# A change to a kernel

A Trainium2 kernel in raw Bass. Each change is traced through the code before it is run; then its result is given, and at the end why.

## The inputs

From the reference program:

~~~python
D_MODEL = 1024
BATCH = 1
SEQ = 512
DEPTH = 2
EPS = 1e-6
ROPE_BASE = 10000.0
MASK_VALUE = -1e30
LOG_FLOOR = 1e-20
HG_HEADS = 4
HG_DK = 128
HG_DV = 128
HG_WIDTH = HG_HEADS * HG_DV
HG_CHUNK = 64
MLA_HEADS = 8
MLA_D_NOPE = 64
MLA_D_ROPE = 32
MLA_D_V = 64
MLA_D_C = 256
MLA_D_CQ = 768
MLA_WIDTH = MLA_HEADS * MLA_D_V
MLA_Q_BLOCK = 128
RET_HEADS = 4
RET_DK = 64
RET_DV = 128
RET_WIDTH = RET_HEADS * RET_DV
RET_CHUNK = 128
IN_SIZES = (
    HG_HEADS * HG_DK, HG_HEADS * HG_DK, HG_WIDTH, HG_WIDTH,
    MLA_D_CQ, MLA_D_C, MLA_D_ROPE, MLA_WIDTH,
    RET_HEADS * RET_DK, RET_HEADS * RET_DK, RET_WIDTH, RET_WIDTH,
    D_MODEL, D_MODEL, D_MODEL,
)
D_IN = sum(IN_SIZES)
kernel_name = "hybrid_hgrn2_mla_retention_block"
_drawn_inputs = setup_inputs
def setup_inputs(seed: int = 0) -> dict:
    key = jax.random.key(seed)
    ks = jax.random.split(key, 20)
    f32 = jnp.float32
    def nrm(k, shape, fan_in):
        return jax.random.normal(k, shape, f32) * (fan_in ** -0.5)
    def gain(k, shape):
        return 1.0 + 0.01 * jax.random.normal(k, shape, f32)
    return {
        "x": jax.random.normal(ks[0], (BATCH, SEQ, D_MODEL), f32),
        "c": jax.random.normal(ks[1], (BATCH, D_MODEL), f32),
        "positions": jnp.broadcast_to(jnp.arange(SEQ, dtype=jnp.int32), (BATCH, SEQ)),
        "norm_g": gain(ks[2], (DEPTH, D_MODEL)),
        "w_mod": 0.5 * nrm(ks[3], (DEPTH, D_MODEL, 3 * D_MODEL), D_MODEL),
        "b_mod": 0.01 * jax.random.normal(ks[4], (DEPTH, 3 * D_MODEL), f32),
        "w_in": nrm(ks[5], (DEPTH, D_MODEL, D_IN), D_MODEL),
        "hg_lb_logits": 0.5 * jax.random.normal(ks[6], (DEPTH, HG_HEADS * HG_DK), f32),
        "hg_onorm_g": gain(ks[7], (DEPTH, HG_DV)),
        "mla_g_cq": gain(ks[8], (DEPTH, MLA_D_CQ)),
        "mla_w_uq": nrm(ks[9], (DEPTH, MLA_D_CQ, MLA_HEADS * (MLA_D_NOPE + MLA_D_ROPE)), MLA_D_CQ),
        "mla_g_ckv": gain(ks[10], (DEPTH, MLA_D_C)),
        "mla_w_ukv": nrm(ks[11], (DEPTH, MLA_D_C, MLA_HEADS * (MLA_D_NOPE + MLA_D_V)), MLA_D_C),
        "w_pa": nrm(ks[12], (DEPTH, HG_WIDTH, D_MODEL), HG_WIDTH),
        "w_pb": nrm(ks[13], (DEPTH, MLA_WIDTH, D_MODEL), MLA_WIDTH),
        "w_pc": nrm(ks[14], (DEPTH, RET_WIDTH, D_MODEL), RET_WIDTH),
        "w_out": nrm(ks[15], (DEPTH, D_MODEL, D_MODEL), D_MODEL),
        "final_g": gain(ks[16], (D_MODEL,)),
    }
def setup_inputs(seed=0):
    import zlib
    import numpy as np
    out = dict(_drawn_inputs(seed))
    spreads = {}
    factors = {'norm_g': 8.0,
     'b_mod': 5.592,
     'hg_lb_logits': 8.0,
     'hg_onorm_g': 8.0,
     'mla_g_cq': 8.0,
     'mla_w_uq': 2.892,
     'mla_g_ckv': 8.0,
     'final_g': 5.726}
    for name, (base, spread) in spreads.items():
        noise = np.random.default_rng([zlib.crc32(name.encode()), seed]).standard_normal(out[name].shape)
        drawn = base * np.exp(spread * noise) if base else spread * noise
        out[name] = __import__('jax').numpy.asarray(drawn.astype(out[name].dtype))
    for name, factor in factors.items():
        out[name] = (out[name] * factor).astype(out[name].dtype)
    return out
~~~

## The kernel

This version passes the check below. Parts that the changes do not touch are left out, as marked.

~~~python
from contextlib import ExitStack
import concourse.bass as bass
import numpy as np
from concourse import mybir
F32 = mybir.dt.float32
F32R = mybir.dt.float32r
BF16 = mybir.dt.bfloat16
I32 = mybir.dt.int32
U32 = mybir.dt.uint32
ACT = mybir.ActivationFunctionType
ALU = mybir.AluOpType
AX = mybir.AxisListType
P = 128
D_MODEL, SEQ, DEPTH = 1024, 512, 2
DT = D_MODEL // P
CH = SEQ // P
# ... lines 17 to 19 left out
CQT, CKT = D_CQ // P, D_C // P
# ... lines 21 to 25 left out
assert np.exp(SIG_MIN) > LOG_FLOOR
ROUND = 12582912.0
PI_BELOW = 3.1415925
# ... lines 29 to 34 stand in the diff
BASE = 4
OFF = {}
_at = 0
# ... lines 38 to 51 left out
    kind = item[0]
    if kind in ("pa", "pb", "pc"):
# ... lines 54 to 72 left out
    made = [0] * len(BATCH)
# ... lines 74 to 108 left out
        for kind, steps in zip(("f", "q", "i", "g"), hg_first(h)):
# ... lines 110 to 198 left out
        kind = s[0]
# ... lines 200 to 216 left out
        elif kind in ("hg_pv", "ret_pv"):
            use("o", (kind, s[1]))
        elif kind in ("hg_out", "ret_out", "cq_norm", "ckv_norm"):
# ... lines 220 to 258 left out
USES, BANK_USES = zip(*[build_uses(layer) for layer in range(DEPTH)])
# ... lines 260 to 298 left out
N_CST = _at
# ... lines 300 to 320 left out
class Counter:
    def __init__(self, layer, per_layer):
        self.layer, self.per_layer = layer, per_layer
# ... lines 324 to 326 left out
    def at(self, sem, k):
        self.asked[id(sem)] = max(k, self.asked.get(id(sem), 0))
        return sum(self.per_layer[id(sem)][:self.layer]) + k
    def new(self, sem, k):
        return self.asked.get(id(sem), 0) < k
# ... lines 332 to 334 left out
    def made(self, sem):
        self.own[id(sem)] = self.own.get(id(sem), 0) + 1
        return self.at(sem, self.own[id(sem)])
def build(nc, x_t, positions, cst, decay, params_cur, params_nxt, w_stream, w_mod, w_mod_first, out_t):
    ctx = ExitStack()
    with ctx:
        def sb(name, shape, dt=F32):
            return ctx.enter_context(nc.sbuf_tensor(name, shape, dt))
        def sem(name):
            return ctx.enter_context(nc.semaphore(name))
        KB = 1024
        h_hi = sb("h_hi", [P, DT, SEQ], F32R)
# ... lines 347 to 355 left out
        cs = sb("cs", [P, N_CST])
# ... lines 357 to 360 left out
        rstd = sb("rstd", [P, SEQ])
        gate_x, gate_t = sb("gate_x", [P, 2, SEQ]), sb("gate_t", [P, 2, SEQ])
        t1, t2, y_t = sb("t1", [P, SEQ]), sb("t2", [P, SEQ]), sb("y_t", [P, SEQ])
        sq_sum = sb("sq_sum", [P, SEQ])
# ... lines 365 to 370 left out
        def at(name, offset, shape, dt=F32):
            return nc.alloc_sbuf_tensor_at(name, shape, dt, offset=arena + offset)
# ... lines 373 to 393 left out
        sq_t = at("sq_t", 98 * KB, [P, SEQ])
# ... lines 395 to 411 left out
        lb_t, lb_e = at("lb_t", 94 * KB, [P, HG_HEADS]), at("lb_e", 95 * KB, [P, DEPTH, HG_HEADS])
        cond_t, scale_b = at("cond_t", 92 * KB, [P, DT]), at("scale_b", 93 * KB, [P, DT])
        pos_i = at("pos_i", 72 * KB, [P, SEQ], I32)
# ... lines 415 to 421 stand in the diff
        def pc(name):
            a, b = CUR[name]
# ... lines 424 to 436 left out
        ident, ones, eps, one = c("ident"), c("ones"), c("eps"), c("one")
        bank = {n: ctx.enter_context(nc.psum_tensor("ps_" + n, [P, SEQ], F32)) for n in BANKS}
        per_layer = {}
        def signal(name):
            s = sem(name)
# ... lines 442 to 444 left out
        free = {n: signal("free_" + n) for n in BANKS}
        raw_in = [sem(f"raw_in{i}") for i in range(RING)]
        extra_in = [sem(f"extra_in{i}") for i in range(len(EXTRA))]
# ... lines 448 to 454 stand in the diff
        gate_sig, silu_done, sigma_ready = (signal(n) for n in ("gate_sig", "silu_done", "sigma_ready"))
        hz_ln, hz_u, k_built, log_f = (signal(n) for n in ("hz_ln", "hz_u", "k_built", "log_f"))
# ... lines 457 to 462 left out
        x_sq, x_sum = signal("x_sq"), signal("x_sum")
        cur_in, nxt_in, lb_d_ready, lb_e_ready = (signal(n) for n in ("cur_in", "nxt_in", "lb_d_ready", "lb_e_ready"))
# ... lines 465 to 473 stand in the diff
        def weights(layer, i):
            if layer == 0 and i in EXTRA:
                n = EXTRA.index(i)
# ... lines 477 to 481 left out
        def _(sp):
            def load(layer, i):
                n = elements_of(ITEMS[i])
                src = w_stream[layer, ITEM_BASE[i]:ITEM_BASE[i] + P * n].rearrange("(p n) -> p n", p=P)
                if layer == 0 and i in EXTRA:
                    sp.dma_start(raw_extra[:, EXTRA.index(i), 0:n], src).then_inc(extra_in[EXTRA.index(i)], 16)
                    return
                r = RING_AT[layer, i]
                if r >= RING:
                    before_layer, before = RING_ITEMS[r - RING]
                    sp.wait_ge(w_lo_ready, before_layer * N_ITEMS + before + 1)
                sp.dma_start(raw[:, r % RING, 0:n], src).then_inc(raw_in[r % RING], 16)
            sp.dma_start(cs[:, 0:N_EARLY], cst[:, 0:N_EARLY]).then_inc(early_in, 16)
            for j in range(0, DT, 2):
                sp.dma_start(x[:, j:j + 2, :], x_t[:, j:j + 2, :]).then_inc(x_in[j // 2], 16)
            for j in range(DT):
                if j >= MOD_RING:
                    sp.wait_ge(pro_mod_sum, j - MOD_RING + 1)
                sp.dma_start(pro_w[:, j % MOD_RING, :, :], w_mod_first[j]).then_inc(pro_in[j % MOD_RING], 16)
                if j < len(BATCH):
                    load(0, j)
            sp.dma_start(cs[:, N_EARLY:], cst[:, N_EARLY:]).then_inc(const_in, 16)
            sp.wait_ge(tables, 1)
            for q in range(0, P, RET_DK // 2):
                half = slice(q, q + RET_DK // 2)
                sp.dma_start(sin_ret[half, :], trig[0:RET_DK // 2, :]).then_inc(tables_in, 16)
                sp.dma_start(cos_ret[half, :], trig[RET_DK // 2:RET_DK, :]).then_inc(tables_in, 16)
            for q in range(0, P, ROPE // 2):
                first = P - ROPE // 2 if q % (2 * ROPE) < ROPE else P - ROPE
                sp.dma_start(sin_mla[q:q + ROPE // 2, :], trig[first:first + ROPE // 2, :]).then_inc(tables_in, 16)
            for layer in range(DEPTH):
                for i in range(len(BATCH) if layer == 0 else 0, N_ITEMS):
                    load(layer, i)
                    if layer == 0 and i == len(BATCH) + RING:
# ... lines 516 to 523 stand in the diff
        def _(pool):
            low = pro_squares[:DT // 2]
            for j in range(1, DT // 2):
                pool.wait_ge(pro_sq, j + 1)
                nc.gpsimd.tensor_tensor(low[0], low[0], low[j], ALU.add).then_inc(pro_low, 1)
                pool.wait_ge(pro_low, j)
            for layer in range(DEPTH):
                e = Counter(layer, per_layer)
                for i, it in enumerate(ITEMS):
                    n = elements_of(it)
                    whole, hi, lo = weights(layer, i)
                    pool.wait_ge(w_hi_ready, e.at(w_hi_ready, i + 1))
                    for a in range(0, n, P):
# ... lines 537 to 542 stand in the diff
            for layer in range(DEPTH):
                e = Counter(layer, per_layer)
                def take(key):
                    b, k = USES[layer][key]
                    if k > 0:
                        if e.new(free[b], k):
                            pe.wait_ge(free[b], e.at(free[b], k))
                    return bank[b]
                def done(ins, key):
                    ins.then_inc(full[e.bank_of(key)], 1)
                def moving(kind, t, k):
                    if kind == "pa":
                        if e.new(y_ready, k + 1):
                            pe.wait_ge(y_ready, e.at(y_ready, k + 1))
                        return y_hi[:, k, :], y_lo[:, k, :]
                    if kind == "pb":
                        if e.new(y_ready, CH + k + 1):
                            pe.wait_ge(y_ready, e.at(y_ready, CH + k + 1))
                        return y_hi[:, k, :], y_lo[:, k, :]
                    if kind == "pc":
                        if e.new(y_ready, 2 * CH + k + 1):
                            pe.wait_ge(y_ready, e.at(y_ready, 2 * CH + k + 1))
                        return yc_hi[:, k, :], yc_lo[:, k, :]
                    if kind in ("mq", "mr") and t == 0:
                        if e.new(cqn_ready, k + 1):
                            pe.wait_ge(cqn_ready, e.at(cqn_ready, k + 1))
                        return cq_hi[:, k, :], cq_lo[:, k, :]
                    if kind in ("mq", "mv"):
                        if e.new(cqn_ready, CQT + k + 1):
                            pe.wait_ge(cqn_ready, e.at(cqn_ready, CQT + k + 1))
                        return ckv_hi[:, k, :], ckv_lo[:, k, :]
                    if kind == "wo":
                        if e.new(mg_ready, k + 1):
                            pe.wait_ge(mg_ready, e.at(mg_ready, k + 1))
                        return mg_hi[:, k, :], mg_lo[:, k, :]
                    if e.new(h_ready, k + 1):
                        pe.wait_ge(h_ready, e.at(h_ready, k + 1))
                    return h_hi[:, k, :], h_lo[:, k, :]
                def first_step(i, k):
# ... lines 582 to 593 stand in the diff
                    behind = 3
                    for step in range(DT + behind):
# ... lines 596 to 598 left out
                def mod_columns(j):
# ... lines 600 to 604 left out
                    for what, dst in enumerate(columns_of):
# ... lines 606 to 608 left out
                        last = nc.tensor.matmul(dst, pro_acc[:, j % 2, what * P:(what + 1) * P], ones[:, 0:1],
                                                start=False, stop=True)
                    last.then_inc(pro_mod_sum, 1)
                def fill(n):
                    for _ in range(n):
                        nc.tensor.matmul(bank["st1"][:], ones, x[:, 0, :], start=True, stop=True)
                def first_batch():
                    dst = take(("ssq",))
                    pe.wait_ge(x_in[0], 16)
                    fill(FILL[0])
                    pe.wait_ge(pro_low, DT // 2 - 1)
                    nc.tensor.matmul(dst[:], ones, pro_squares[0], start=True, stop=False)
                    fill(FILL[1])
                    pe.wait_ge(pro_high, DT // 2 - 1)
                    done(nc.tensor.matmul(dst[:], ones, pro_squares[DT // 2], start=False, stop=True), ("ssq",))
# ... lines 624 to 636 left out
                def item(it):
                    i = ITEM_AT[it]
                    pe.wait_ge(w_lo_ready, e.at(w_lo_ready, i + 1))
                    _, w_h, w_l = weights(layer, i)
                    for t, (nk, m, first, step) in enumerate(tiles_of(it)):
                        dst = take((it, t))
                        for k in range(nk):
                            hi, lo = moving(it[0], t, k)
                            a = first + k * step
                            wh, wl = w_h[:, a:a + m], w_l[:, a:a + m]
                            nc.tensor.matmul(dst[0:m, :], wh, hi, start=(k == 0), stop=False)
                            nc.tensor.matmul(dst[0:m, :], wh, lo, start=False, stop=False)
                            last = nc.tensor.matmul(dst[0:m, :], wl, hi, start=False, stop=(k == nk - 1))
                        done(last, (it, t))
                def values_item(it):
                    i = ITEM_AT[it]
                    pe.wait_ge(w_lo_ready, e.at(w_lo_ready, i + 1))
                    _, w_h, w_l = weights(layer, i)
                    for t in range(CH):
                        dst = take((it, t))
                        r = slice(t * P, (t + 1) * P)
                        for k in range(CKT):
                            hi, lo = moving("mv", 0, k)
                            wh, wl = w_h[:, k * CH * P:(k + 1) * CH * P], w_l[:, k * CH * P:(k + 1) * CH * P]
                            nc.tensor.matmul(dst[:], hi[:, r], wh, start=(k == 0), stop=False)
                            nc.tensor.matmul(dst[:], hi[:, r], wl, start=False, stop=False)
                            last = nc.tensor.matmul(dst[:], lo[:, r], wh, start=False, stop=(k == CKT - 1))
                        done(last, (it, t))
                def retention_values(j):
                    i = ITEM_AT[("rv", j)]
                    pe.wait_ge(w_lo_ready, e.at(w_lo_ready, i + 1))
                    _, w_h, w_l = weights(layer, i)
                    for k in range(DT // CH * j, DT // CH * (j + 1)):
                        a = k % (DT // CH) * CH * P
                        wh, wl = w_h[:, a:a + CH * P], w_l[:, a:a + CH * P]
                        for t in range(CH):
                            dst = take(("rv", t)) if k == 0 else bank[e.bank_of(("rv", t))]
                            r = slice(t * P, (t + 1) * P)
                            nc.tensor.matmul(dst[:], h_hi[:, k, r], wh, start=(k == 0), stop=False)
                            nc.tensor.matmul(dst[:], h_hi[:, k, r], wl, start=False, stop=False)
                            last = nc.tensor.matmul(dst[:], h_lo[:, k, r], wh, start=False, stop=(k == DT - 1))
                            if k == DT - 1:
                                done(last, ("rv", t))
                    if j < CH - 1:
                        last.then_inc(rv_read, 1)
                def transposes(key, src):
                    dst = take(key)
# ... lines 684 to 689 stand in the diff
                def weighted_values(key, values, weights):
                    dst = take(key)
                    for k in range(CH):
                        last = nc.tensor.matmul(dst[:, k * P:], values(k), weights[:, k, k * P:],
                                                start=(k == 0), stop=(k == CH - 1))
                    done(last, key)
                for s in SCHEDULE[layer]:
                    kind = s[0]
# ... lines 698 to 705 stand in the diff
                        if ITEM_AT[s[1:]] == 0:
                            first_items()
# ... lines 708 to 716 left out
                    elif kind == "mm" and s[2] < 6:
                        h, n = s[1:]
                        pe.wait_ge(x_built, e.at(x_built, 7 * h + n + 1))
                        dst = take(("lv", h, n))
                        left, right = (hg_x[:, n % 2, :], hg_x[:, n % 2, :]) if n < 5 else (hg_x[:, 0, :], hg_x[:, 1, :])
                        for k in range(CH):
                            r = slice(k * P, (k + 1) * P)
                            if n < 5:
                                late = right[:, r].rearrange("p (b s m) -> p b s m", s=2, m=LEVELS[n])[:, :, 1, :]
                                last = nc.tensor.matmul(dst[:, k * P // 2:(k + 1) * P // 2], left[:, r], late, start=True, stop=True)
                            else:
                                last = nc.tensor.matmul(dst[:, r], left[:, r], right[:, r], start=True, stop=True)
                        done(last, ("lv", h, n))
                    elif kind == "mm":
                        h = s[1]
                        pe.wait_ge(x_built, e.at(x_built, 7 * h + 7))
                        d0 = take(("cross0", h))
# ... lines 734 to 769 left out
                    elif kind == "mla_t":
                        h, qi = s[1:]
                        pe.wait_ge(free[e.bank_of(("mla_s", h, qi))], e.use(free, ("mla_s", h, qi)))
                        dst = take(s)
                        for k in range(qi + 1):
                            last = nc.tensor.transpose(dst[:, k * P:(k + 1) * P], mla_p[:, qi % 2, k * P:(k + 1) * P], ident)
                        done(last, s)
# ... lines 777 to 782 left out
                    elif kind == "ret_s":
                        h, k = s[1:]
                        if e.new(ret_qk_ready, 4):
                            pe.wait_ge(ret_qk_ready, e.at(ret_qk_ready, 4))
                        r = slice(RET_DK * (h % 2), RET_DK * (h % 2) + RET_DK)
                        dst = take(s)
                        done(nc.tensor.matmul(dst[:, 0:SEQ - k * P], ret_k[r, h // 2, k * P:(k + 1) * P],
# ... lines 790 to 796 left out
                    elif kind == "mod_sum":
                        pe.wait_ge(mod_done, e.at(mod_done, (s[1] + 1) * DT))
                        dst = take(s)
                        for j in range(MOD_W // P):
# ... lines 801 to 808 stand in the diff
            act.dma_start(pos_i[:], positions[0:1, :].to_broadcast([P, SEQ])).then_inc(pos_in, 16)
            act.dma_start(nxt[:], params_nxt[DEPTH]).then_inc(par_in, 16)
            act.dma_start(cur[:], params_cur[0]).then_inc(cur_in, 16)
            act.wait_ge(early_in, 16)
            A(cond_t[:], c("c"), ACT.Exp, scale=-1.0).then_inc(cond_e, 1)
            act.wait_ge(lb_d_ready, 1)
            A(lb_e[:], lb_e[:], ACT.Exp).then_inc(lb_e_ready, 1)
            for j in range(DT):
                act.wait_ge(x_in[j // 2], 16)
                A(pro_squares[j], x[:, j, :], ACT.Square).then_inc(pro_sq, 1)
            for layer in range(DEPTH):
                e = Counter(layer, per_layer)
                gated = []
                def split(i):
# ... lines 823 to 825 left out
                    whole, hi, _ = weights(layer, i)
                    if layer == 0 and i in EXTRA:
                        act.wait_ge(extra_in[EXTRA.index(i)], 16)
# ... lines 829 to 838 left out
                    A(hi[:, 0:n], whole[:, 0:n], ACT.Copy).then_inc(w_hi_ready, 1)
                def rsqrt_of(key, width):
                    act.wait_ge(full[e.bank_of(key)], e.use(full, key))
                    src = bank[e.bank_of(key)]
                    A(rstd[:], src[:], ACT.Ln, scale=1.0 / width, bias=eps).then_inc(free[e.bank_of(key)], 1)
                    act.wait_ge(free[e.bank_of(key)], e.use(free, key))
                    A(rstd[:], rstd[:], ACT.Exp, scale=-0.5).then_inc(rstd_ready, 1)
                def gate(it):
# ... lines 847 to 855 left out
                    A(t_n, x_n, ACT.Exp, scale=-1.0).then_inc(act_link, 1)
# ... lines 857 to 859 left out
                    if it[0] in MERGES:
# ... lines 861 to 867 left out
                        A((sigma if mixer else sigma_a)[:, j % 3, :], t_n, ACT.Exp, scale=-1.0).then_inc(sigma_ready, 1)
                    else:
                        A(t_n, t_n, ACT.Exp, scale=-1.0).then_inc(gate_sig, 1)
                def copy_out(key, dst, src=None):
                    act.wait_ge(full[e.bank_of(key)], e.use(full, key))
                    src = bank[e.bank_of(key)] if src is None else src
                    A(dst, src[:], ACT.Copy).then_inc(free[e.bank_of(key)], 1)
                def item(it):
# ... lines 876 to 880 left out
                    if kind == "f":
                        act.wait_ge(free[e.bank_of((it, 0))], e.use(free, (it, 0)))
                        A(hz_b[:], hz_a[:], ACT.Exp, scale=-1.0).then_inc(act_link, 1)
# ... lines 884 to 886 left out
                        A(hz_c[:], hz_b[:], ACT.Exp, scale=-1.0).then_inc(act_link, 1)
                        act.wait_ge(act_link, e.made(act_link))
                        A(hz_c[:], hz_c[:], ACT.Ln, scale=one_lb[:, j:j + 1], bias=lb[:, j:j + 1]).then_inc(log_f, 1)
# ... lines 890 to 892 left out
                    elif kind in ("cq", "ckv"):
# ... lines 894 to 898 left out
                        A(sq_t[:], src[:], ACT.Square).then_inc(cq_sq, 1)
# ... lines 900 to 904 left out
                    elif kind == "mq":
# ... lines 906 to 910 left out
                        A(mla_q[0:NOPE, 0, :], src[0:NOPE, :], ACT.Copy, scale=MLA_SCALE)
# ... lines 912 to 914 left out
                        A(mla_q[NOPE:P, 1, :], src[NOPE:P, :], ACT.Copy, scale=MLA_SCALE).then_inc(free[e.bank_of((it, 0))], 1)
                    elif kind == "mr":
                        if j:
                            act.wait_ge(q_ready, e.at(q_ready, 2 * j))
                        copy_out((it, 0), sq_sum[:])
# ... lines 920 to 928 left out
                    elif kind == "pc":
                        for m in (2 * j, 2 * j + 1):
                            act.wait_ge(mg_t, e.at(mg_t, m + 1))
                            A(mg_hi[:, m, :], merged[:, m, :], ACT.Copy).then_inc(mg_hi_ready, 1)
                    elif kind == "wo":
                        act.wait_ge(free[e.bank_of((it, 0))], e.use(free, (it, 0)))
# ... lines 935 to 940 stand in the diff
                if layer:
                    split(0)
                    split(1)
                for s in MIXERS_FIRST[layer]:
                    kind = s[0]
                    if kind == "norm" and layer == 0:
                        rsqrt_of(("ssq",), D_MODEL)
# ... lines 948 to 957 left out
                    elif kind == "norm":
                        rsqrt_of(("ssq",), D_MODEL)
# ... lines 960 to 965 left out
                        A(lb_e[:], lb_e[:], ACT.Exp).then_inc(lb_e_ready, 1)
# ... lines 967 to 970 left out
                    elif kind == "hz" and s[2] == 1:
                        h = s[1]
                        act.wait_ge(hz_u, e.at(hz_u, h + 1))
                        A(hz_a[:], hz_a[:], ACT.Exp, scale=-1.0).then_inc(act_link, 1)
                        act.wait_ge(act_link, e.made(act_link))
                        A(hg_k[:, h % 2, :], hz_a[:], ACT.Copy, scale=one_lb[:, h:h + 1]).then_inc(k_built, 1)
# ... lines 977 to 980 left out
                    elif kind == "ex":
                        h, n = s[1:]
                        act.wait_ge(d_ready, e.at(d_ready, 7 * h + n + 1))
                        if n < 5:
                            A(hg_e[:, n % 2, :], hg_e[:, n % 2, :], ACT.Exp).then_inc(e_ready, 1)
                        elif n == 5:
                            act.wait_ge(x_built, e.at(x_built, 7 * h + 5))
                            A(hg_e[:, 0, :], hg_e[:, 1, :], ACT.Exp, scale=-1.0).then_inc(act_link, 1)
                            act.wait_ge(act_link, e.made(act_link))
                            A(hg_e[:, 1, :], hg_e[:, 1, :], ACT.Exp).then_inc(e_ready, 1)
                        else:
# ... lines 992 to 994 left out
                            A(hg_e6[:, 1, :], b[:, P:], ACT.Exp).then_inc(e_ready, 1)
# ... lines 996 to 1012 left out
                    elif kind in ("hg_out", "ret_out"):
# ... lines 1014 to 1017 left out
                        A((y_hi if kind == "hg_out" else yc_hi)[:, s[1], :], y_t[:], ACT.Copy).then_inc(y_hi_ready, 1)
                    elif kind in NORM_TILES:
# ... lines 1020 to 1022 left out
                        for j in NORM_TILES[kind]:
                            act.wait_ge(cqn_t, e.at(cqn_t, n0 + j + 1))
                            A(his[:, j, :], raws[:, j, :], ACT.Copy).then_inc(cqn_hi, 1)
                    elif kind == "mla_s":
# ... lines 1027 to 1034 left out
                        A(mla_p[:, qi % 2, 0:w], src[:, 0:w], ACT.Exp, bias=neg_max[:, qi:qi + 1]).then_inc(free[e.bank_of(s)], 1)
# ... lines 1036 to 1043 left out
                    elif kind == "mla_rs":
# ... lines 1045 to 1049 left out
                        A(rstd[own, :], src[other, :], ACT.Ln).then_inc(act_link, 1)
                        act.wait_ge(act_link, e.made(act_link))
                        A(rstd[own, :], rstd[own, :], ACT.Exp, scale=-1.0).then_inc(rstd_ready, 1)
                    elif kind == "mla_y" and s[1] % 2 == 1:
# ... lines 1054 to 1057 left out
                        A(y_hi[:, pair, :], y_t[:], ACT.Copy).then_inc(y_hi_ready, 1)
# ... lines 1059 to 1062 left out
                                act.wait_ge(mod_done, e.at(mod_done, n - 1))
                            act.dma_start(mod_w[:, n % 2, :], w_mod[MOD_BASE[layer] + n]).then_inc(mod_in[n % 2], 16)
                assert e.own[id(act_link)] == PER_LAYER[layer]["act_link"], e.own[id(act_link)]
# ... lines 1066 to 1072 stand in the diff
            links = [0]
            def link(ins):
                links[0] += 1
                ins.then_inc(pro_link, 1)
# ... lines 1077 to 1084 stand in the diff
                def ret_rope(key, dst):
                    dve.wait_ge(full[e.bank_of(key)], e.use(full, key))
# ... lines 1087 to 1089 left out
                    for a in range(0, P, half):
                        first = a % RET_DK == 0
                        b = slice(a + half, a + RET_DK) if first else slice(a - half, a)
                        last = V.scalar_tensor_tensor(t2[a:a + half, :], ps[b, :], -1.0 if first else 1.0, sin_ret[b, :],
                                                      ALU.mult, ALU.mult)
                    last.then_inc(free[e.bank_of(key)], 1)
# ... lines 1096 to 1098 left out
                def mla_rope(t, blocks):
                    if 0 in blocks:
                        V.tensor_tensor(t1[:], t[:], trig[:], ALU.mult)
                    for n in blocks:
                        a = slice(n * ROPE, (n + 1) * ROPE)
                        b = slice((n ^ 1) * ROPE, ((n ^ 1) + 1) * ROPE)
                        last = V.tensor_tensor(t2[a, :], t[b, :], sin_mla[b, :], ALU.mult)
                    return last
# ... lines 1107 to 1129 left out
                def item(it):
# ... lines 1131 to 1146 left out
                    elif kind in ("cq", "ckv"):
# ... lines 1148 to 1150 left out
                        if j == 0:
                            V.tensor_copy(total, sq_t[:]).then_inc(cq_sum, 1)
                            dve.wait_ge(cq_sum, e.made(cq_sum))
                        else:
                            V.tensor_tensor(total, total, sq_t[:], ALU.add).then_inc(cq_sum, 1)
                            dve.wait_ge(cq_sum, e.made(cq_sum))
                    elif kind in ("pa", "pb", "pc"):
                        mixer = "abc".index(kind[1])
# ... lines 1159 to 1176 left out
                    elif kind == "mq":
                        r = slice(0, NOPE) if j % 2 == 0 else slice(NOPE, P)
                        V.tensor_scalar(mla_q[NOPE:P, 0, :], sq_sum[r, :], MLA_SCALE, None, ALU.mult)
                        V.tensor_scalar(mla_q[0:NOPE, 1, :], sq_sum[r, :], MLA_SCALE, None, ALU.mult).then_inc(q_ready, 1)
# ... lines 1181 to 1183 left out
                    elif kind in ("rq", "rk"):
                        if layer == 0:
# ... lines 1186 to 1197 stand in the diff
                            for t in hg_at:
                                V.memset(diagonal(t), 0.0)
# ... lines 1200 to 1204 left out
                        V.tensor_tensor_scan(hg_b[:, h % 2, :], c("reset"), hz_c[:], 0.0, ALU.mult, ALU.add).then_inc(b_ready, 1)
                        dve.wait_ge(b_ready, e.made(b_ready))
# ... lines 1207 to 1217 stand in the diff
                    if before > 0:
                        dve.wait_ge(x_built, e.at(x_built, before))
# ... lines 1220 to 1238 left out
                def level_operands(h, n):
                    q, k = hg_q[:, h % 2, :], hg_k[:, h % 2, :]
                    dve.wait_ge(e_ready, e.at(e_ready, 7 * h + n + 1))
                    if e.new(k_built, h + 1):
# ... lines 1243 to 1273 left out
                def level_select(h, n):
# ... lines 1275 to 1282 left out
                    if n < 5:
# ... lines 1284 to 1288 left out
                        ins = V.copy_predicated(dst, mask[:, None, :, :].to_broadcast([P, CH, b, m]), src)
                    else:
                        ins = V.copy_predicated(diagonal(hg_at[h % 2]), mask[:, None, :].to_broadcast([P, CH, P]),
                                                ps[:].rearrange("p (c t) -> p c t", t=P))
                    ins.then_inc(free[e.bank_of(("lv", h, n))], 1)
# ... lines 1294 to 1300 left out
                def lower_bounds():
# ... lines 1302 to 1308 left out
                    V.tensor_tensor(lb_e[:], lg, lb_t[:, None, :].to_broadcast([P, DEPTH, HG_HEADS]), ALU.subtract).then_inc(lb_d_ready, 1)
# ... lines 1310 to 1352 left out
                def first_norm():
# ... lines 1354 to 1363 left out
                    for j in range(1, DT // 2):
                        dve.wait_ge(pro_sq, DT // 2 + j + 1)
                        V.tensor_tensor(high[0], high[0], high[j], ALU.add).then_inc(pro_high, 1)
                        dve.wait_ge(pro_high, j)
                    for j in range(DT + 1):
# ... lines 1369 to 1384 left out
                        if j >= 1:
                            dve.wait_ge(norm_hi, e.at(norm_hi, j))
                            V.scalar_tensor_tensor(h_lo[:, i, :], (t1, t2)[i % 2][:], shift[:, i:i + 1],
                                                   h_hi[:, i, :].bitcast(F32), ALU.add, ALU.subtract).then_inc(h_ready, 1)
# ... lines 1389 to 1391 left out
                for s in MIXERS_FIRST[layer]:
# ... lines 1393 to 1395 left out
                    elif kind == "norm":
                        next_rstd()
                        for j in range(DT + 1):
# ... lines 1399 to 1403 left out
                            if j >= 1:
                                i = j - 1
                                dve.wait_ge(norm_hi, e.at(norm_hi, i + 1))
                                V.scalar_tensor_tensor(h_lo[:, i, :], (t1, t2)[i % 2][:], shift[:, i:i + 1],
                                                       h_hi[:, i, :].bitcast(F32), ALU.add, ALU.subtract).then_inc(h_ready, 1)
# ... lines 1409 to 1420 left out
                    elif kind in ("hg_out", "ret_out"):
# ... lines 1422 to 1425 left out
                        if kind == "hg_out":
                            ins = V.scalar_tensor_tensor(y_t[:], ps[:], pc("onorm"), rstd[:], ALU.mult, ALU.mult)
                        else:
                            ins = V.tensor_tensor(y_t[:], ps[:], rstd[:], ALU.mult)
                        ins.then_inc(free[e.bank_of(key)], 1)
                        dve.wait_ge(free[e.bank_of(key)], e.use(free, key))
                        V.tensor_tensor(y_t[:], y_t[:], hg_g[:, h % 2, :] if kind == "hg_out" else ret_g[:], ALU.mult).then_inc(y_t_ready, 1)
# ... lines 1433 to 1451 left out
                    elif kind == "kr_rope":
                        dve.wait_ge(free[e.bank_of((("kr", 0), 0))], e.use(free, (("kr", 0), 0)))
                        if layer == 0:
                            dve.wait_ge(tables_in, TABLES_IN)
                            dve.wait_ge(tables_mla, 16 * 3)
# ... lines 1457 to 1480 left out
                    elif kind == "mr_rope":
                        key = (("mr", s[1]), 0)
                        dve.wait_ge(free[e.bank_of(key)], e.use(free, key))
                        mla_rope(sq_sum, range(P // ROPE)).then_inc(dve_link, 1)
                        dve.wait_ge(dve_link, e.made(dve_link))
                        V.tensor_tensor(sq_sum[:], t1[:], t2[:], ALU.add).then_inc(dve_link, 1)
# ... lines 1487 to 1492 left out
                    elif kind == "mla_y":
# ... lines 1494 to 1497 left out
                        V.tensor_tensor(y_t[own, :], bank["o"][own, :], rstd[own, :], ALU.mult).then_inc(free[e.bank_of(key)], 1)
                        dve.wait_ge(free[e.bank_of(key)], e.use(free, key))
                        if h % 2 == 1:
                            V.tensor_tensor(y_t[:], y_t[:], mla_g[:, (h // 2) % 2, :], ALU.mult).then_inc(y_t_ready, 1)
# ... lines 1502 to 1513 left out
                    elif kind == "mod_acc":
# ... lines 1515 to 1517 left out
                        if k == 0:
                            if sec:
                                dve.wait_ge(full[e.bank_of(("mod_sum", sec - 1))], e.use(full, ("mod_sum", sec - 1)))
                            ins = V.tensor_scalar(mod_acc[:], mod_w[:, n % 2, :], cond[:, k:k + 1], None, ALU.mult)
                        else:
                            ins = V.scalar_tensor_tensor(mod_acc[:], mod_w[:, n % 2, :], cond[:, k:k + 1], mod_acc[:],
                                                         ALU.mult, ALU.add)
                        ins.then_inc(mod_done, 1)
                        dve.wait_ge(mod_done, e.made(mod_done))
                    elif kind == "mod_sum":
                        what, part = divmod(s[1], MOD_SECTIONS // 3)
                        r = slice(part * (MOD_W // P), (part + 1) * (MOD_W // P))
                        if what and e.new(nxt_in, 16):
# ... lines 1531 to 1533 left out
                        dst, bias = ((gate, pc("b_gate")), (shift, pn("b_shift")), (scale_g, pn("b_scale")))[what]
                        V.tensor_tensor(dst[:, r], ps, bias[:, r], ALU.add).then_inc(free[e.bank_of(s)], 1)
                        dve.wait_ge(free[e.bank_of(s)], e.use(free, s))
# ... lines 1537 to 1548 stand in the diff
    def put(name, a):
        cs[:, CST[name][0]:CST[name][1]] = a
    i = np.arange(P)
    put("ident", np.eye(P))
    put("ones", 1.0)
# ... lines 1554 to 1571 left out
    return cs, decay.transpose(1, 0, 2).astype(np.float32)
# ... lines 1573 to 1575 left out
    kind, j = item
# ... lines 1577 to 1581 left out
    at = {"q": "a_q", "f": "a_f", "i": "a_i", "g": "a_g", "cq": "b_cq", "ckv": "b_ckv", "bg": "b_g", "rq": "c_q", "rk": "c_k",
          "cg": "c_g", "ma": "m_a", "mb": "m_b", "mc": "m_c"}
    if kind in at:
# ... lines 1585 to 1602 left out
    if kind in ("pa", "pb", "pc"):
        return cols(a["w_" + kind][l], 2 * P * j, 2 * P).reshape(P, -1)
    return cols(a["w_out"][l], P * j, P).reshape(P, -1)
def lay_out(a):
    a = {k: np.asarray(v) for k, v in a.items()}
    cs, decay = constants()
# ... lines 1609 to 1638 left out
def kernel(**inputs):
# ... lines 1640 to 1643 left out
    ins = [nc.dram_tensor(n, list(v.shape), mybir.dt.from_np(v.dtype), kind="ExternalInput").ap() for n, v in arrays.items()]
# ... lines 1645 to 1649 left out
~~~

## The check

Each version is built for the chip and then run in the instruction-level simulator with its race detector on. The run must end, and the outputs must be finite and agree with the reference within bounds. A version can fail by a data race, a semaphore race, a deadlock, NaN or inf, wrong values, a read of memory that it has not written, or a refusal by the build. The simulator fills memory that was never written with NaN and refuses most reads of bytes that still belong to an earlier tile. The race detector takes semaphore waits and drains, with what follows from them, as order. Queue order serves between TensorE's matmuls and transposes, except in the row-tile case below; on another engine it does not order a compute instruction's write after an earlier compute instruction's read, whatever the distance. It also counts as data races, when nothing orders them, two engines on one PSUM bank and 32-partition quadrant, reads included; two matmuls from different row tiles of one tiling mode into one bank and quadrant; and two Pool instructions in which different Q7 cores both read or both write the same 16 partitions, the cores being counted from each operand's start partition. A wait on an engine's compute instruction covers its earlier compute instructions. Most reads of SBUF or PSUM bytes last written under another tensor's name are refused, padding included.

## Change 1, to the kernel above

~~~diff
--- before.py
+++ after.py
@@ -29,6 +29,9 @@
 MOD_RING = 6
 DVE_TERMS = 6
 FILL = (3, 2, 2, 1)
+FILL_NORM = (1, 3)
+POOL_OUT = (0, 1)
+OUT_ORDER = (2, 3, 0, 4, 5, 1, 6, 7)
 TABLE_SET = "natural_log_exp_and_others"
 LINKS = {"act": 104, "dve": 38}
 LEVELS = (64, 32, 16, 8, 4)
@@ -415,7 +418,7 @@
         pos_f, ang, turn = at("pos_f", 74 * KB, [P, SEQ]), at("ang", 76 * KB, [P, SEQ]), at("turn", 78 * KB, [P, SEQ])
         red = at("red", 80 * KB, [P, SEQ])
         sq_more = at("sq_more", 84 * KB, [P, 4, SEQ])
-        o_t = at("o_t", 0, [P, DT, SEQ])
+        o_t = at("o_t", 48 * KB, [P, DT, SEQ])
         def c(name):
             a, b = CST[name]
             return cs[:, a:b]
@@ -448,7 +451,6 @@
         mod_in = [signal(f"mod_in{i}") for i in range(2)]
         w_hi_ready = signal("w_hi_ready")
         w_lo_ready = signal("w_lo_ready")
-        sq_sum_ready = sem("sq_sum_ready")
         act_link, dve_link = signal("act_link"), signal("dve_link")
         rstd_ready = signal("rstd_ready")
         norm_t, norm_hi, h_ready = signal("norm_t"), signal("norm_hi"), signal("h_ready")
@@ -465,9 +467,9 @@
         mod_done = signal("mod_done")
         names = ("early_in", "const_in", "pos_in", "par_in", "cond_e", "cond_ready", "pro_link", "pro_mod_done",
                  "pro_mod_sum", "angles", "tables", "tables_in", "tables_mla", "pro_sq", "pro_low", "pro_high", "fin_sum", "fin_link",
-                 "fin_rstd", "fin_out", "stored")
+                 "fin_rstd", "fin_wide", "fin_x", "fin_out", "fin_pool", "stored")
         (early_in, const_in, pos_in, par_in, cond_e, cond_ready, pro_link, pro_mod_done, pro_mod_sum, angles, tables,
-         tables_in, tables_mla, pro_sq, pro_low, pro_high, fin_sum, fin_link, fin_rstd, fin_out, stored) = (sem(n) for n in names)
+         tables_in, tables_mla, pro_sq, pro_low, pro_high, fin_sum, fin_link, fin_rstd, fin_wide, fin_x, fin_out, fin_pool, stored) = (sem(n) for n in names)
         pro_in = [sem(f"pro_in{i}") for i in range(MOD_RING)]
         x_in = [sem(f"x_in{i}") for i in range(DT // 2)]
         pro_squares = (sq_sum[:], sq_t[:], sq_more[:, 0, :], sq_more[:, 1, :], y_t[:], t1[:], sq_more[:, 2, :], sq_more[:, 3, :])
@@ -516,8 +518,11 @@
                         sp.wait_ge(tables_in, TABLES_IN)
                         for q in (0, ROPE, 3 * ROPE):
                             sp.dma_start(trig[q:q + ROPE, :], trig[2 * ROPE:3 * ROPE, :]).then_inc(tables_mla, 16)
-            for j in range(DT):
-                sp.wait_ge(fin_out, j + 1)
+            for j in OUT_ORDER:
+                if j in POOL_OUT:
+                    sp.wait_ge(fin_pool, POOL_OUT.index(j) + 1)
+                else:
+                    sp.wait_ge(fin_out, j - len(POOL_OUT) + 1)
                 sp.dma_start(out_t[:, j, :], o_t[:, j, :]).then_inc(stored, 16)
             sp.wait_ge(stored, 16 * DT)
         @block.gpsimd
@@ -537,6 +542,10 @@
                         r = slice(a, a + P)
                         ins = nc.gpsimd.tensor_tensor(lo[:, r], whole[:, r], hi[:, r].bitcast(F32), ALU.subtract)
                     ins.then_inc(w_lo_ready, 1)
+            pool.wait_ge(fin_x, len(POOL_OUT))
+            pool.wait_ge(fin_wide, 1)
+            for j in POOL_OUT:
+                nc.gpsimd.tensor_tensor(o_t[:, j, :], o_t[:, j, :], y_t[:], ALU.mult).then_inc(fin_pool, 1)
         @block.tensor
         def _(pe):
             pe.wait_ge(early_in, 16)
@@ -582,12 +591,14 @@
                     if k == 0:
                         pe.wait_ge(w_lo_ready, e.at(w_lo_ready, i + 1))
                     dst = take((ITEMS[i], 0)) if k == 0 else bank[e.bank_of((ITEMS[i], 0))]
-                    hi, lo = moving("f", 0, k)
                     _, wh, wl = weights(layer, i)
                     wh, wl = wh[:, k * P:(k + 1) * P], wl[:, k * P:(k + 1) * P]
-                    nc.tensor.matmul(dst[:], wh, hi, start=(k == 0), stop=False)
-                    nc.tensor.matmul(dst[:], wh, lo, start=False, stop=False)
-                    last = nc.tensor.matmul(dst[:], wl, hi, start=False, stop=(k == DT - 1))
+                    if e.new(norm_hi, k + 1):
+                        pe.wait_ge(norm_hi, e.at(norm_hi, k + 1))
+                    nc.tensor.matmul(dst[:], wh, h_hi[:, k, :], start=(k == 0), stop=False)
+                    nc.tensor.matmul(dst[:], wl, h_hi[:, k, :], start=False, stop=False)
+                    hi, lo = moving("f", 0, k)
+                    last = nc.tensor.matmul(dst[:], wh, lo, start=False, stop=(k == DT - 1))
                     if k == DT - 1:
                         done(last, (ITEMS[i], 0))
                 def first_items():
@@ -684,6 +695,15 @@
                     for k in range(CH):
                         last = nc.tensor.transpose(dst[:, k * P:(k + 1) * P], src(k), ident)
                     done(last, key)
+                def norm_sums(upto, dst):
+                    pe.wait_ge(x_sum, upto * (DT - 1))
+                    nc.tensor.matmul(dst[:], ones, sq_sum[:], start=True, stop=False)
+                    norm_fill(FILL_NORM[0])
+                    pe.wait_ge(x_sq, upto * DT)
+                    return nc.tensor.matmul(dst[:], ones, sq_t[:], start=False, stop=True)
+                def norm_fill(n):
+                    for _ in range(n):
+                        nc.tensor.matmul(bank["s0"][:], ones, cs[:, 0:SEQ], start=True, stop=True)
                 def column_sums(key, src):
                     dst = take(key)
                     done(nc.tensor.matmul(dst[:], ones, src, start=True, stop=True), key)
@@ -698,8 +718,9 @@
                     if kind == "norm" and layer == 0:
                         first_batch()
                     elif kind == "norm":
-                        pe.wait_ge(sq_sum_ready, layer)
-                        column_sums(("ssq",), sq_sum[:])
+                        pe.wait_ge(free["s0"], e.at(free["s0"], 0))
+                        done(norm_sums(layer, take(("ssq",))), ("ssq",))
+                        norm_fill(FILL_NORM[1])
                     elif kind == "item" and layer == 0 and s[1:] in BATCH:
                         continue
                     elif kind == "item":
@@ -801,8 +822,9 @@
                             last = nc.tensor.matmul(dst[:, j:j + 1], mod_acc[:, j * P:(j + 1) * P], ones[:, 0:1],
                                                     start=True, stop=True)
                         done(last, s)
-            pe.wait_ge(sq_sum_ready, DEPTH)
-            nc.tensor.matmul(bank["misc"][:], ones, sq_sum[:], start=True, stop=True).then_inc(fin_sum, 1)
+                if layer == DEPTH - 1:
+                    pe.wait_ge(free["s0"], e.at(free["s0"], BANK_USES[layer]["s0"]))
+                    norm_sums(DEPTH, bank["misc"]).then_inc(fin_sum, 1)
         @block.scalar
         def _(act):
             A = nc.scalar.activation
@@ -935,6 +957,8 @@
                         if j >= 1:
                             act.wait_ge(x_sum, e.at(x_sum, j))
                         A(sq_t[:], x[:, j, :], ACT.Square).then_inc(x_sq, 1)
+                        if layer == DEPTH - 1 and j in POOL_OUT:
+                            A(o_t[:, j, :], x[:, j, :], ACT.Copy, scale=c("final_g")[:, j:j + 1]).then_inc(fin_x, 1)
                 def h_hi_of(j):
                     act.wait_ge(norm_t, e.at(norm_t, j + 1))
                     A(h_hi[:, j, :], (t1, t2)[j % 2][:], ACT.Identity, bias=shift[:, j:j + 1]).then_inc(norm_hi, 1)
@@ -1066,7 +1090,8 @@
             act.wait_ge(fin_sum, 1)
             A(rstd[:], bank["misc"][:], ACT.Ln, scale=1.0 / D_MODEL, bias=eps).then_inc(fin_link, 1)
             act.wait_ge(fin_link, 1)
-            A(rstd[:], rstd[:], ACT.Exp, scale=-0.5).then_inc(fin_rstd, 1)
+            A(bank["o"][:], rstd[:], ACT.Exp, scale=-0.5).then_inc(fin_rstd, 1)
+            A(y_t[:], rstd[:], ACT.Exp, scale=-0.5).then_inc(fin_wide, 1)
         @block.vector
         def _(dve):
             V = nc.vector
@@ -1077,8 +1102,6 @@
                 dve.wait_ge(pro_link, links[0])
             for layer in range(DEPTH):
                 e = Counter(layer, per_layer)
-                if layer:
-                    dve.wait_ge(sq_sum_ready, layer)
                 gated = []
                 def lo_part(dst, full_value, hi, sig):
                     V.tensor_tensor(dst, full_value, hi.bitcast(F32), ALU.subtract).then_inc(sig, 1)
@@ -1186,12 +1209,12 @@
                             dve.wait_ge(tables_in, TABLES_IN)
                         ret_rope((it, 0), (ret_q if kind == "rq" else ret_k)[:, j, :])
                     elif kind == "wo":
+                        if j >= 1:
+                            add_square(j - 1)
                         dve.wait_ge(full[e.bank_of((it, 0))], e.use(full, (it, 0)))
                         ps = bank[e.bank_of((it, 0))]
                         V.scalar_tensor_tensor(x[:, j, :], ps[:], gate[:, j:j + 1], x[:, j, :], ALU.mult, ALU.add).then_inc(free[e.bank_of((it, 0))], 1)
                         dve.wait_ge(free[e.bank_of((it, 0))], e.use(free, (it, 0)))
-                        if j >= 1:
-                            add_square(j - 1)
                 def hz(h, n):
                     if n == 1:
                         if h == 0:
@@ -1207,11 +1230,8 @@
                 def add_square(j):
                     dve.wait_ge(x_sq, e.at(x_sq, j + 1))
                     ins = V.tensor_copy(sq_sum[:], sq_t[:]) if j == 0 else V.tensor_tensor(sq_sum[:], sq_sum[:], sq_t[:], ALU.add)
-                    if j < DT - 1:
-                        ins.then_inc(x_sum, 1)
-                        dve.wait_ge(x_sum, e.made(x_sum))
-                    else:
-                        ins.then_inc(sq_sum_ready, 1)
+                    ins.then_inc(x_sum, 1)
+                    dve.wait_ge(x_sum, e.made(x_sum))
                 def level_exponents(h, n):
                     b = hg_b[:, h % 2, :]
                     before = 7 * h + (-1, -1, 1, 2, 3, 4, 0)[n]
@@ -1537,12 +1557,10 @@
                         if what == 2:
                             V.scalar_tensor_tensor(dst[:, r], dst[:, r], 1.0, pn("norm_g")[:, r], ALU.add, ALU.mult).then_inc(dve_link, 1)
                             dve.wait_ge(dve_link, e.made(dve_link))
-                    elif kind == "end":
-                        add_square(DT - 1)
                 assert e.own[id(dve_link)] == PER_LAYER[layer]["dve_link"], e.own[id(dve_link)]
             dve.wait_ge(fin_rstd, 1)
-            for j in range(DT):
-                V.scalar_tensor_tensor(o_t[:, j, :], x[:, j, :], c("final_g")[:, j:j + 1], rstd[:], ALU.mult, ALU.mult)\
+            for j in range(len(POOL_OUT), DT):
+                V.scalar_tensor_tensor(o_t[:, j, :], x[:, j, :], c("final_g")[:, j:j + 1], bank["o"][:], ALU.mult, ALU.mult)\
                     .then_inc(fin_out, 1)
 def constants():
     cs = np.zeros((P, N_CST), np.float32)
~~~

### Trace

1. Diff in order.
- Constants `FILL_NORM`, `POOL_OUT`, `OUT_ORDER` are added.
- `o_t` moves from arena 0 to 48 KB, 16 KB per partition.
- `sq_sum_ready` goes; `fin_wide`, `fin_x`, `fin_pool` come.
- SP stores in a new order, on `fin_out` or `fin_pool`.
- Pool multiplies `o_t[0]`, `o_t[1]` by `y_t`.
- `first_step` waits `norm_hi`, and `h_ready` only before the `lo` matmul.
- `norm_sums`/`norm_fill` use `sq_sum`, `sq_t` and bank `s0`.
- Layer 1's "norm" and the last sum (`misc`) use them.
- ACT writes `o_t[0:2]` during the last `wo` items.
- ACT puts the final rstd into bank `o` and `y_t`.
- DVE loses its layer-start wait and the "end" add; `add_square(j-1)` moves ahead of the x update; the final loop covers j = 2..7.

2. Do the `x_sum` counts agree? `add_square` now runs at wo 1..7 with arguments 0..6, each with `ins.then_inc(x_sum, 1)`, so 7 a layer. The old code incremented only for `j < DT - 1`, also 7, so offsets in `Counter.at` stay. `norm_sums` waits `upto * (DT - 1)`: 7 before layer 1, 14 at the end. `x_sq` rises 8 per layer; the waits are 8 and 16. Numerically, `sq_sum` holds squares 0..6 and `sq_t` holds square 7; both pass through `ones` into one accumulation, start then stop. The sum is complete.

3. Can the moved add deadlock? At wo 1 DVE waits `x_sq` 1; ACT makes it after `free` of wo 0, which DVE signalled earlier. At wo 4 DVE waits `x_sq` 4, which needs free of wo 3 and `x_sum` 3, both made by then. At wo 7 `x_sum` 7 follows `x_sq` 7. ACT's square 7 then needs `x_sum` 7 and free of wo 7, which DVE gives next. PE's matmuls for wo 7 do not need the add. The chain runs through.

4. Can `sq_sum` or `sq_t` be overwritten while PE reads them? PE's second matmul increments `full` of ("ssq",), and TensorE matmuls complete in order. ACT's `rsqrt_of` waits that `full` before anything later in ACT's list can rewrite `sq_t` or `sq_sum`, including `A(sq_t[:], src[:], ACT.Square)` and `copy_out((it, 0), sq_sum[:])`. DVE's next add comes after `next_rstd`, behind ACT's result. Within a layer, square j waits `x_sum` j, so DVE has read the older square. Both reuses are ordered.

5. What did `sq_sum_ready` cover besides the sum? It made PE wait for DVE's "end". `x_sum` = 7 is raised before DVE's update for wo 7, so the first `norm_sums` matmul may start with that update pending. Its target is the ssq bank, or `misc` at the end. A conflict needs wo 7, or a later mod_sum, to share that bank. The `free["s0"]` wait closes s0 only. Bank assignment and the schedule are left out, so no conflict is shown. DVE's own removed wait was on its own increment, and `dve.wait_ge(x_sum, e.made(x_sum))` plus the wo free wait cover its writes.

6. Is `norm_fill` legal in `s0`? Before layer 1, `e.at(free["s0"], 0)` gives the total of layer 0's releases; at the end `BANK_USES[layer]["s0"]` gives all of layer 1's. No reader of s0 is left in either case. The fills write `s0`, so they put nothing into the ssq accumulation in its separate bank. The next user of s0 is PE itself in queue order, and its first matmul starts afresh. The moving operand `cs[:, 0:SEQ]` is constants loaded in the prologue, spanning `N_EARLY` perhaps; layer 0 work on masks and tables precedes it. The width 512 fits one bank.

7. Does `first_step` read an unfinished operand? `h_hi[:, k, :]` is ACT's output and `norm_hi` is its own increment, in order k; DVE's `e.at(norm_hi, i + 1)` uses the same numbering. `moving` then waits `h_ready` k+1 before `h_lo`. For k = 0 the matmul starts the bank, and k = 7 stops with the lo term. The three products are the same as before in another order. In layer 1 `norm_hi` 1 follows DVE's `norm_t`, hence all DVE reads of layer 0, which replaces the order lost for this bank.

8. ACT's `o_t` writes: `A(o_t[:, j, :], x[:, j, :], ACT.Copy, scale=c("final_g")[:, j:j + 1])`. Copy with a column scale is already used for `hg_k`. x[j] is final, since ACT waited its wo free. `fin_x` reaches 2. Bytes 48 to 52 KB may have earlier tenants in the arena. The wo items follow `y_ready` and all `mg_ready` through PE, so attention and merge tenants are finished; only tensors live during wo could clash. Their offsets are left out, so no clash is shown.

9. The Pool part: it waits `fin_x` 2 and `fin_wide` 1, then computes `o_t * y_t`, all SBUF, both written under those names. Both instructions have equal start partition 0, so each Q7 core keeps to its own partitions. `y_t` is rewritten by ACT after `fin_sum`; its earlier readers gave `y_ready`, which PE waited before the projections. The `fin_wide` increment sits on the writer itself.

10. Bank `o`: ACT writes fp32, and its last DVE readers fed `y_ready` as well. PE's last matmuls touch `misc` and `s0`. DVE waits `fin_rstd`, and takes one PSUM input beside SBUF x; the Trainium skill's PSUM page allows one PSUM tensor input to a VectorE instruction. ACT's second Exp reads `rstd` and writes SBUF, so it does not meet DVE on the bank.

11. Stores: the DVE loop j = 2..7 gives `fin_out` 1..6; SP waits j - 1, so j = 2 waits 1 and j = 7 waits 6. Tiles 0 and 1 wait `fin_pool` 1 and 2. All eight tiles are stored, and `stored` reaches 128.

12. Forecast: every printed chain closes. The riskiest new access is the first `norm_sums` matmul, now freed by `x_sum` one update early; its bank is separate as far as the lines show, and s0 has its own `free` wait. The early `o_t` write at 48 KB comes second. A pass is expected; if it fails, a data race on one of these two is the likely form.

Verdict before the run: it passes the check (chance of passing: 73 in 100).

### Result

The version passed the check.

## Why change 1 passed

A near version failed with a data race:

~~~text
PsumBankConflict: PSUM bank conflict (core 0): Activation READ(ps_o) and the earlier DVE READ(ps_o) both use PSUM bank 6, partitions 0-31, and nothing orders them: the earlier instruction is DVE instruction #1132 and engine Activation is only synchronized with DVE instructions through #1126.
[cut]
~~~

From that version to this one:

~~~diff
--- before.py
+++ after.py
@@ -546,5 +546,5 @@
             pool.wait_ge(fin_wide, 1)
             for j in POOL_OUT:
-                nc.gpsimd.tensor_tensor(o_t[:, j, :], o_t[:, j, :], rstd[:], ALU.mult).then_inc(fin_pool, 1)
+                nc.gpsimd.tensor_tensor(o_t[:, j, :], o_t[:, j, :], y_t[:], ALU.mult).then_inc(fin_pool, 1)
         @block.tensor
         def _(pe):
@@ -1092,6 +1092,5 @@
             act.wait_ge(fin_link, 1)
             A(bank["o"][:], rstd[:], ACT.Exp, scale=-0.5).then_inc(fin_rstd, 1)
-            act.wait_ge(fin_rstd, 1)
-            A(rstd[:], bank["o"][:], ACT.Copy).then_inc(fin_wide, 1)
+            A(y_t[:], rstd[:], ACT.Exp, scale=-0.5).then_inc(fin_wide, 1)
         @block.vector
         def _(dve):
~~~

The near version broke at the end, where the final rstd has two kinds of reader. DVE takes it from PSUM, as `bank["o"][:]` in the loop over `range(len(POOL_OUT), DT)`. Pool needs it in SBUF, because the Trainium skill's PSUM page gives GpSimd no PSUM access.

The near version made Pool's copy with `A(rstd[:], bank["o"][:], ACT.Copy)`, after `act.wait_ge(fin_rstd, 1)`. That wait covers only ACT's own Exp. The same `fin_rstd` also releases DVE's loop, so ACT and DVE both read bank `o` with nothing between them. The message names this: Activation READ(ps_o) against DVE READ(ps_o), bank 6, with DVE instruction #1132 beyond the #1126 that Activation is synchronized with. The rule, in the check and on the PSUM page, counts two reads by two engines on one bank and quadrant as a conflict.

Here `A(y_t[:], rstd[:], ACT.Exp, scale=-0.5)` computes the value again from SBUF `rstd`. ACT's only access to bank `o` in the tail is then the write that raises `fin_rstd`, and DVE waits for that. `rstd` still holds the Ln result, ordered by `act.wait_ge(fin_link, 1)`, and is not overwritten. Pool waits for `fin_wide` and reads `y_t`.

On a chip. No chip run of this version is shown, and a pass in the simulator leaves that open.

The trace in hindsight. The forecast was right. Step 10 decided it: "ACT's second Exp reads `rstd` and writes SBUF, so it does not meet DVE on the bank". That is the near version's fault, seen and closed, although step 12 ranked `norm_sums` and the early `o_t` write as riskier.

Step 9 stands in "Both instructions have equal start partition 0, so each Q7 core keeps to its own partitions": `o_t[:, j, :]` and `y_t[:]` all start at partition 0. Step 1 is wrong in "during the last `wo` items": the condition `layer == DEPTH - 1 and j in POOL_OUT` places the two writes at `wo` items 0 and 1 of the last layer, which are its first two.

Steps 5, 6 and 8 rested on left-out lines: bank assignment, the last readers of `s0`, and the arena tenants at 48 KB. The result settles those for the simulator.

To carry over. When a final value is put into a PSUM bank for one engine and is also needed in SBUF, check that the SBUF copy is not made by a second engine reading that bank after the same semaphore has released the first reader.
